# A change to a kernel

A Trainium2 kernel in Tile. Each change is traced through the code before it is run; then its result is given, and at the end why.

## The inputs

From the reference program:

~~~python
D_MODEL = 1024
BATCH = 1
SEQ = 1024
DEPTH = 1
DEC_BATCH = 1
DEC_SEQ = 32
PAST_LEN = 512
CHUNK = 64
HG_HEADS = 4
HG_DK = 128
HG_DV = 128
HG_QK_WIDTH = HG_HEADS * HG_DK
HG_WIDTH = HG_HEADS * HG_DV
ML_HEADS = 4
ML_DK = 128
ML_DV = 128
ML_QK_WIDTH = ML_HEADS * ML_DK
ML_WIDTH = ML_HEADS * ML_DV
XA_HEADS = 4
XA_DH = 128
XA_WIDTH = XA_HEADS * XA_DH
N_MEM = 256
N_BRANCH = 3
BRANCH_WIDTH = 512
D_FF = 2816
CONV_W = 3
NORM_EPS = 1e-6
IN_SPLITS = (HG_QK_WIDTH, HG_QK_WIDTH, HG_WIDTH, HG_WIDTH,
             ML_QK_WIDTH, ML_QK_WIDTH, ML_WIDTH, ML_WIDTH, ML_HEADS, ML_HEADS,
             XA_WIDTH, N_BRANCH * D_MODEL)
N_IN = (2 * HG_QK_WIDTH + 2 * HG_WIDTH + 2 * ML_QK_WIDTH + 2 * ML_WIDTH
        + 2 * ML_HEADS + XA_WIDTH + N_BRANCH * D_MODEL)
kernel_name = 'hgrn2_mlstm_memxattn_convffn_stream_step'
~~~

The reference program's inputs, by name, type and shape:

~~~text
x_prompt: float32 [1, 1024, 1024]
x_sample: float32 [1, 32, 1024]
state_hgrn: float32 [1, 1, 4, 128, 128]
state_mlstm_C: float32 [1, 1, 4, 128, 128]
state_mlstm_n: float32 [1, 1, 4, 128]
state_mlstm_m: float32 [1, 1, 4]
state_ffn_conv: float32 [1, 1, 2, 2816]
cache_mem_k: float32 [1, 1, 256, 4, 128]
cache_mem_v: float32 [1, 1, 256, 4, 128]
mem_prompt: float32 [1, 256, 1024]
norm1: float32 [1, 1024]
w_in: float32 [1, 1024, 7688]
b_in: float32 [1, 7688]
ml_fgate_bias: float32 [1, 4]
hg_lb_logits: float32 [2, 512]
hg_norm: float32 [1, 512]
ml_norm: float32 [1, 512]
mem_norm: float32 [1, 1024]
w_mem_kv: float32 [1, 1024, 1024]
w_branch: float32 [1, 3, 512, 1024]
w_out: float32 [1, 1024, 1024]
norm2: float32 [1, 1024]
w_up: float32 [1, 1024, 5632]
ffn_conv_w: float32 [1, 3, 2816]
ffn_conv_b: float32 [1, 2816]
w_down: float32 [1, 2816, 1024]
final_norm: float32 [1024]
~~~

## The kernel

This version passes the check below. Parts that the changes do not touch are left out, as marked.

~~~python
from contextlib import ExitStack
import numpy as np
import concourse.bass as bass
import concourse.tile as tile
from concourse import mybir
from concourse.masks import make_identity
from concourse._compat import with_exitstack
F32 = mybir.dt.float32
F32R = mybir.dt.float32r
U8 = mybir.dt.uint8
AF = mybir.ActivationFunctionType
ALU = mybir.AluOpType
AX = mybir.AxisListType
P = 128
D = 1024
KD = 8
TP = 1024
TS = 32
T = TP + TS
NG = 3
GW = T // NG
H = 4
DH = 128
NM = 256
FF = 2816
NF = FF // P
EPS = 1e-6
SCALE = float(np.float32(128 ** -0.5))
XSCALE = 128 ** -0.5
NEG = -1.0e30
LEVELS = (1, 2, 4, 8, 16, 32, 64)
NMASK = 5
CHUNKS = [(c * P, P) for c in range(8)] + [(TP, TS)]
KC = 2
C_BIN = 0
C_N1 = 60
C_MN = 68
C_N2 = 76
C_FN = 84
C_HGN = 92
C_MLN = 96
C_LB = 100
C_CW = 108
C_CB = C_CW + 3 * NF
C_CS = C_CB + NF
C_BIF = C_CS + 2 * NF
C_FGB = C_BIF + 1
C_SM = C_FGB + 1
NPAR = C_SM + 1
JW = 1170
NJ = 11
class Flow:
    def __init__(self):
        self.now, self.chains, self.done = 0.0, [], {}
    def start(self, gen, lat=0.0, need=None, key=None):
        self.chains.append([self.now + lat, need, gen, key])
        self.pump()
    def mark(self, key, lat=0.0):
        self.done[key] = self.now + lat
    def _ready(self, c):
        t = c[0]
        if c[1] is not None:
            if c[1] not in self.done:
                return None
            t = max(t, self.done[c[1]])
        return t
    def _step(self, c):
        try:
            cost, lat, need = next(c[2])
        except StopIteration:
            self.chains.remove(c)
            if c[3] is not None:
                self.done[c[3]] = self.now
            return
        self.now += cost
        c[0], c[1] = self.now + lat, need
    def pump(self):
        while True:
            for c in self.chains:
                t = self._ready(c)
                if t is not None and t <= self.now:
                    self._step(c)
                    break
            else:
                return
    def unit(self, cost):
        self.now += cost
        self.pump()
    def wait(self, *keys):
        for key in keys:
            while key not in self.done:
                ready = [t for t in (self._ready(c) for c in self.chains) if t is not None]
                self.now = max(self.now, min(ready))
                self.pump()
@with_exitstack
def stream_step(ctx: ExitStack, tc, I, O):
    nc = tc.nc
    V, S, G, PE = nc.vector, nc.scalar, nc.gpsimd, nc.tensor
    fl = Flow()
    cst = ctx.enter_context(tc.tile_pool(name="cst", bufs=1))
    wp = ctx.enter_context(tc.tile_pool(name="wp", bufs=3))
    xp = ctx.enter_context(tc.tile_pool(name="xp", bufs=3))
    op_ = ctx.enter_context(tc.tile_pool(name="op", bufs=4))
    jp = ctx.enter_context(tc.tile_pool(name="jp", bufs=NJ))
    mp = ctx.enter_context(tc.tile_pool(name="mp", bufs=2))
    dp = ctx.enter_context(tc.tile_pool(name="dp", bufs=1, space=bass.MemoryType.DRAM))
    pg = ctx.enter_context(tc.tile_pool(name="pg", bufs=2, space=bass.MemoryType.PSUM))
    pj = ctx.enter_context(tc.tile_pool(name="pj", bufs=6, space=bass.MemoryType.PSUM))
    def jt(name, w=JW, dt=F32):
        t = jp.tile([P, JW], dt, tag="J", name=name)
        return t[:, 0:w]
    def bank(name):
        return pj.tile([P, 512], F32, tag="pj", name=name)
    def gbank(name):
        return pg.tile([P, 512], F32, tag="pg", name=name)
    def gcols(g):
        return slice(g * GW, (g + 1) * GW)
    warm = cst.tile([P, 1], F32, name="warm")
    V.memset(warm, 1.0)
    S.activation(warm, warm, AF.Sqrt)
    ident = cst.tile([P, P], F32, name="ident")
    make_identity(nc, ident)
    par = cst.tile([P, NPAR], F32, name="par")
    ones2 = cst.tile([P, 2], F32, name="ones2")
    G.memset(ones2, 1.0)
    def col(i, n=1):
        return par[:, i:i + n]
    def rsqrt(ap, w, name, inv):
        a = mp.tile([P, 16], F32, tag="rsa", name=name + "a")[:, 0:w]
        y = mp.tile([P, 16], F32, tag="rsy", name=name + "y", bufs=3)[:, 0:w]
        t = mp.tile([P, 16], F32, tag="rst", name=name + "t")[:, 0:w]
        V.tensor_scalar(out=a, in0=ap, scalar1=inv, scalar2=EPS, op0=ALU.mult, op1=ALU.add)
        S.activation(t, a, AF.Sqrt)
        V.reciprocal(y, t)
        V.scalar_tensor_tensor(out=t, in0=y, scalar=-0.5, in1=y, op0=ALU.mult, op1=ALU.mult)
        V.tensor_tensor(out=t, in0=t, in1=a, op=ALU.mult)
        V.scalar_tensor_tensor(out=y, in0=t, scalar=1.5, in1=y, op0=ALU.add, op1=ALU.mult)
        return y
    staged = [0]
    def load_w(src, kt, n, name, parts=1):
        if staged[0] < 9 and staged[0] % 2:
            st = mp.tile([P, T], F32, tag="tot", name=name + "s", bufs=2)[:, 0:kt * n]
        else:
            st = wp.tile([P, KD * P], F32, tag="ws", name=name + "s", bufs=2)[:, 0:kt * n]
        staged[0] += 1
        nc.sync.dma_start(st, src)
        wh = wp.tile([P, KD * P], F32R, tag="wh", name=name + "h")[:, 0:kt * n]
        wl = wp.tile([P, KD * P], F32R, tag="wl", name=name + "l")[:, 0:kt * n]
        for i in range(parts):
            c = slice(i * kt * n // parts, (i + 1) * kt * n // parts)
            S.copy(wh[:, c], st[:, c])
            V.tensor_tensor(out=wl[:, c], in0=st[:, c], in1=wh[:, c].bitcast(F32), op=ALU.subtract)
        return (wh.rearrange("p (k n) -> p k n", n=n), wl.rearrange("p (k n) -> p k n", n=n))
    def mm3(out, pairs):
        n = len(pairs)
        for i, (lh, ll, rh, rl) in enumerate(pairs):
            PE.matmul(out, lh, rh, start=i == 0, stop=False)
            PE.matmul(out, lh, rl, start=False, stop=False)
            PE.matmul(out, ll, rh, start=False, stop=i == n - 1)
    def split(hi, lo, src):
        S.copy(hi, src)
        V.tensor_tensor(out=lo, in0=src, in1=hi.bitcast(F32), op=ALU.subtract)
    jobs = []
    def job(loads, run):
        jobs.append((loads, run))
    def run_jobs(first):
        pend = [first]
        for i, (loads, run) in enumerate(jobs):
            if not pend:
                pend.append([load_w(*x) for x in loads])
            cur = pend.pop(0)
            for n, _ in enumerate(run(cur)):
                if n == 0:
                    used = len(cur) + sum(len(p) for p in pend)
                    while (j := i + 1 + len(pend)) < len(jobs) and used + len(jobs[j][0]) <= 3:
                        pend.append([load_w(*x) for x in jobs[j][0]])
                        used += len(jobs[j][0])
    def row_stats(tiles, ns, name, junk):
        ss = mp.tile([P, 16], F32, tag="ssn", name=name + "ss", bufs=4)
        G.memset(ss, 1.0)
        for i, (t, n) in enumerate(zip(tiles, ns)):
            S.activation(junk(i)[:n], t[:n], AF.Square, accum_out=ss[:n, i:i + 1])
        return rsqrt(ss[:, 0:len(ns)], len(ns), name, 1.0 / D)
    mem_f = [jt(f"memf{i}", D).rearrange("p (k m) -> p k m", m=NM) for i in range(2)]
    mem_t = [jt(f"memt{i}", D) for i in range(2)]
    mh = [op_.tile([P, T], F32R, tag="oh", name=f"memh{i}")[:, 0:D].rearrange("p (k m) -> p k m", m=NM) for i in range(2)]
    ml = [op_.tile([P, T], F32R, tag="ol", name=f"meml{i}")[:, 0:D].rearrange("p (k m) -> p k m", m=NM) for i in range(2)]
    bbm = mp.tile([P, NM], F32, tag="kc", name="bbm", bufs=1)
    xns = [P, P, GW - 2 * P]
    x_t, x_y = [], []
    def start_loads():
        nc.sync.dma_start(mem_f[0], I["memT"][0])
        nc.scalar.dma_start(par, I["par"])
        first = [load_w(I["w_mem"][0], KD, P, "wm0", parts=2)]
        nc.scalar.dma_start(mem_f[1], I["memT"][1])
        for i in range(2):
            nc.gpsimd.dma_start(mem_t[i], I["mem"][i * P:(i + 1) * P])
        for k in range(KD):
            src, hi, lo = mem_f[k // 4][:, k % 4], mh[k // 4][:, k % 4], ml[k // 4][:, k % 4]
            S.activation(hi, src, AF.Copy, scale=col(C_MN + k))
            V.scalar_tensor_tensor(out=lo, in0=src, scalar=col(C_MN + k), in1=hi.bitcast(F32),
                                   op0=ALU.mult, op1=ALU.subtract)
        y = row_stats(mem_t, (P, P), "mem", lambda i: mem_t[i])
        return first, y
    def mem_bcast(y):
        ps = bank("membb")
        for i in range(2):
            PE.matmul(ps[:, i * P:(i + 1) * P], y[:, i:i + 1].broadcast_to([P, P]), ident, start=True, stop=True)
        S.copy(bbm, ps[:, 0:NM])
    def x_loads(g):
        tiles = []
        for i, n in enumerate(xns):
            t = jt(f"x{g}{i}", D)
            nc.gpsimd.dma_start(t[:n], I["x"][g * GW + i * P:g * GW + i * P + n])
            tiles.append(t)
        def junk(i):
            return op_.tile([P, T], F32R, tag="oh" if (3 * g + i) % 2 else "ol", name=f"xj{g}{i}").bitcast(F32)[:, 0:D]
        y = row_stats(tiles, xns, f"x{g}", junk)
        for i, n in enumerate(xns):
            (G if g else V).tensor_scalar(out=tiles[i][:n], in0=tiles[i][:n], scalar1=y[:n, i:i + 1], scalar2=None,
                                          op0=ALU.mult)
        x_t.append(tiles)
    def x_norm(g):
        for k in range(KD):
            ps = bank(f"n1{g}p{k}")
            o = 0
            for i, n in enumerate(xns):
                PE.transpose(ps[:, o:o + n], x_t[g][i][:n, k * P:(k + 1) * P], ident[:n, :n])
                o += n
            hi, lo = uh[g][:, k], ul[g][:, k]
            S.activation(hi, ps[:, 0:GW], AF.Copy, scale=col(C_N1 + k))
            V.scalar_tensor_tensor(out=lo, in0=ps[:, 0:GW], scalar=col(C_N1 + k), in1=hi.bitcast(F32),
                                   op0=ALU.mult, op1=ALU.subtract)
            yield 0.35, 0.5, None
    uh, ul = [], []
    for g in range(NG):
        a = xp.tile([P, KD, GW], F32R, tag="xh", name=f"uh{g}")
        b = xp.tile([P, KD, GW], F32R, tag="xl", name=f"ul{g}")
        uh.append(a)
        ul.append(b)
    kmh = jt("kmh", H * NM, F32R).rearrange("p (h m) -> p h m", h=H)
    kml = jt("kml", H * NM, F32R).rearrange("p (h m) -> p h m", h=H)
    vmh = jt("vmh", 2 * H * DH, F32R).rearrange("p (a v) -> p a v", a=2)
    vml = jt("vml", 2 * H * DH, F32R).rearrange("p (a v) -> p a v", a=2)
    def mem_tr(h, kv):
        pt = bank(f"pmt{h}").rearrange("p (a v) -> p a v", a=4)
        for a in range(2):
            PE.transpose(pt[:, a], kv[:, a * P:(a + 1) * P], ident)
        c = slice(h * P, (h + 1) * P)
        S.copy(vmh[:, :, c], pt[:, 0:2])
        V.tensor_tensor(out=vml[:, :, c], in0=pt[:, 0:2], in1=vmh[:, :, c].bitcast(F32), op=ALU.subtract)
        yield 0.3, 1.0, None
    def mem_job(i):
        h = i % H
        def run(ws):
            wh, wl = ws[0]
            ps = gbank(f"pm{i}")
            mm3(ps[:, 0:NM], [(wh[:, k], wl[:, k], mh[k // 4][:, k % 4], ml[k // 4][:, k % 4]) for k in range(KD)])
            if i == 0:
                mem_bcast(mem_y)
            kv = mp.tile([P, 2, NM], F32, tag="pe", name=f"kv{i}", bufs=3)[:, 0]
            V.tensor_tensor(out=kv, in0=ps[:, 0:NM], in1=bbm, op=ALU.mult)
            nc.scalar.dma_start(O["mem_k" if i < H else "mem_v"][:, h], kv)
            if i < H:
                S.copy(kmh[:, h], kv)
                V.tensor_tensor(out=kml[:, h], in0=kv, in1=kmh[:, h].bitcast(F32), op=ALU.subtract)
            else:
                fl.start(mem_tr(h, kv), 1.0)
            if i in (2, 4, 6):
                g = i // 2 - 1
                fl.start(x_norm(g), 4.0, key=f"u{g}")
            fl.unit(2.9)
            yield
        job([(I["w_mem"][i], KD, P, f"wm{i}")], run)
    first_w, mem_y = start_loads()
    for g in range(NG):
        x_loads(g)
    for i in range(2 * H):
        mem_job(i)
    masks = cst.tile([P, NMASK, 64], U8, name="masks")
    mneg = cst.tile([P, P], F32, name="mneg")
    outm = cst.tile([H, 2], F32, name="outm")
    ffo = cst.tile([P, NF, 4], F32, name="ffo")
    lb = cst.tile([P, 6, H], F32, name="lb")
    def load_consts(ws):
        mraw = jt("mraw", NMASK * 64).rearrange("p (l j) -> p l j", j=64)
        nc.gpsimd.dma_start(mraw, I["masks"])
        V.tensor_copy(masks, mraw)
        nc.gpsimd.dma_start(mneg, I["mneg"])
        l0 = col(C_LB, 8).rearrange("p (h r) -> p h r", r=2)
        V.tensor_tensor(out=lb[:, 0], in0=l0[:, :, 0], in1=l0[:, :, 1], op=ALU.max)
        V.tensor_tensor(out=lb[:, 1], in0=l0[:, :, 0], in1=lb[:, 0], op=ALU.subtract)
        V.tensor_tensor(out=lb[:, 2], in0=l0[:, :, 1], in1=lb[:, 0], op=ALU.subtract)
        S.activation(lb[:, 1:3], lb[:, 1:3], AF.Exp)
        V.tensor_tensor(out=lb[:, 3], in0=lb[:, 1], in1=lb[:, 2], op=ALU.add)
        V.reciprocal(lb[:, 3], lb[:, 3])
        V.tensor_tensor(out=lb[:, 4], in0=lb[:, 1], in1=lb[:, 3], op=ALU.mult)
        V.tensor_scalar(out=lb[:, 5], in0=lb[:, 4], scalar1=-1.0, scalar2=1.0, op0=ALU.mult, op1=ALU.add)
        return ()
    UNIT = 3.58
    def gemm(wsrc, name, evac, xs, kt=KD, m=P, after=None, need=(), before=None):
        def run(ws):
            wh, wl = ws[0]
            rh, rl = xs
            if before is not None:
                before()
            for g in range(NG):
                if need:
                    fl.wait(need[g])
                ps = gbank(f"{name}p{g}")
                mm3(ps[:m, 0:GW], [(wh[:, k], wl[:, k], rh[g][:, k], rl[g][:, k]) for k in range(kt)])
                evac(g, ps[:m, 0:GW], gcols(g))
                if g == NG - 1 and after is not None:
                    after()
                fl.unit(UNIT)
                yield
        job([(wsrc, kt, m, name)], run)
    UK = [f"u{g}" for g in range(NG)]
    def z(i, evac, after=None, before=None):
        gemm(I["w_in"][i], f"z{i}", evac, (uh, ul), after=after, need=UK, before=before)
    def evac_bias(t, i):
        return lambda g, ps, c: S.activation(t[0][:, c], ps, AF.Identity, bias=col(C_BIN + i))
    def silu_into(t, i):
        def ev(g, ps, c):
            sg = mp.tile([P, GW], F32, tag="sg", name=f"sg{i}_{g}")
            S.activation(sg, ps, AF.Sigmoid, bias=col(C_BIN + i))
            V.scalar_tensor_tensor(out=t[0][:, c], in0=ps, scalar=col(C_BIN + i), in1=sg, op0=ALU.add, op1=ALU.mult)
        return ev
    part = [dp.tile([P, KD, T], F32, name=f"part{i}") for i in range(2)]
    AHEAD = 3
    def merge(br, os_, step, res, keys, last_gate=None, hook=None):
        gts = [None] * KD
        def gate(j):
            i = 36 + br * KD + j
            def before():
                gts[j] = jt(f"gt{br}{j}", T)
            def ev(g, ps, c):
                S.activation(gts[j][:, c], ps, AF.Sigmoid, bias=col(C_BIN + i))
            z(i, ev, before=before, after=last_gate if j == KD - 1 else None)
        def proj(j):
            def run(ws):
                wh, wl = ws[0]
                fl.wait(*keys)
                gt = gts[j]
                if step:
                    old = jt(f"old{br}{j}", T)
                    nc.gpsimd.dma_start(old, part[step - 1][:, j, :])
                for g in range(NG):
                    c = gcols(g)
                    ps = bank(f"pb{br}{j}{g}")
                    mm3(ps[:, 0:GW], [(wh[:, k], wl[:, k], os_[k][0][:, c], os_[k][1][:, c]) for k in range(H)])
                    V.tensor_tensor(out=gt[:, c], in0=ps[:, 0:GW], in1=gt[:, c], op=ALU.mult)
                    if step:
                        V.tensor_tensor(out=old[:, c], in0=old[:, c], in1=gt[:, c], op=ALU.add)
                    if g == NG - 1:
                        if step < 2:
                            nc.gpsimd.dma_start(part[step][:, j, :], old if step else gt)
                        else:
                            res.append(old)
                    if hook is not None:
                        hook(j, g)
                    fl.unit(UNIT / 2)
                    yield
            job([(I["w_br"][br, j], H, P, f"wb{br}{j}")], run)
# ... lines 365 to 369 left out
    def otile(nm):
        return (op_.tile([P, T], F32R, tag="oh", name=nm + "h"), op_.tile([P, T], F32R, tag="ol", name=nm + "l"))
    xos = [None] * H
    xq = [None] * H
    def xq_job(h):
        nm = f"x{h}"
        def before():
            kc = mp.tile([P, NM], F32, tag="kc", name=nm + "kc", bufs=1)
            nc.gpsimd.dma_start(kc, I["cache_k"][:, h])
            vc = mp.tile([P, 2, DH], F32, tag="vc", name=nm + "vc", bufs=1)
            nc.gpsimd.dma_start(vc, I["cache_v"][:, h * DH:(h + 1) * DH].rearrange("(a p) v -> p a v", p=P))
            qs = mp.tile([P, TS], F32, tag="qs", name=nm + "qs")
            xq[h] = (jt(nm + "qh", T, F32R), jt(nm + "ql", T, F32R), qs, kc, vc)
            xos[h] = otile(f"xo{h}")
        def ev(g, ps, c):
            qh, ql, qs = xq[h][0:3]
            S.activation(qh[:, c], ps, AF.Identity, bias=col(C_BIN + 32 + h))
            V.scalar_tensor_tensor(out=ql[:, c], in0=ps, scalar=col(C_BIN + 32 + h), in1=qh[:, c].bitcast(F32),
                                   op0=ALU.add, op1=ALU.subtract)
            if g == NG - 1:
                S.activation(qs, ps[:, GW - TS:GW], AF.Identity, bias=col(C_BIN + 32 + h))
        z(32 + h, ev, before=before, after=lambda: fl.mark(f"xq{h}", UNIT + 1.5))
    def attend(h, pr):
        qh, ql, qs, kc, vc = xq[h]
        oh, ol = xos[h]
        cs = CHUNKS[2 * pr:2 * pr + 2]
        n = cs[0][1]
        nc_ = len(cs)
        w = nc_ * n
        nm = f"x{h}{pr}"
        plb = bank(nm + "l")
        pl = plb.rearrange("p (a m) -> p a m", a=2)
        for i, (t0, _) in enumerate(cs):
            if pr < 4:
                c = slice(t0, t0 + n)
                PE.matmul(pl[:, i], qh[:, c], kmh[:, h], start=True, stop=False)
                PE.matmul(pl[:, i], qh[:, c], kml[:, h], start=False, stop=False)
                PE.matmul(pl[:, i], ql[:, c], kmh[:, h], start=False, stop=True)
            else:
                PE.matmul(pl[:n, i], qs, kc, start=True, stop=True)
        st = mp.tile([P, 4, 2], F32, tag="xst", name=nm + "st", bufs=4)
        V.reduce_max(out=st[:n, 0, 0:nc_], in_=pl[:n, 0:nc_], axis=AX.X)
        V.tensor_scalar(out=st[:n, 1, 0:nc_], in0=st[:n, 0, 0:nc_], scalar1=-XSCALE, scalar2=None, op0=ALU.mult)
        pe = mp.tile([P, 2, NM], F32, tag="pe", name=nm + "pe", bufs=3)
        for i in range(nc_):
            S.activation(pe[:n, i], pl[:n, i], AF.Exp, bias=st[:n, 1, i:i + 1], scale=XSCALE,
                         accum_out=st[:n, 2, i:i + 1])
        V.reciprocal(st[:n, 3, 0:nc_], st[:n, 2, 0:nc_])
        for i in range(nc_):
            V.tensor_scalar(out=pe[:n, i], in0=pe[:n, i], scalar1=st[:n, 3, i:i + 1], scalar2=None, op0=ALU.mult)
        yield 0.36 * nc_, 4.5, None
        tp = bank(nm + "t").rearrange("p (a t) -> p a t", a=2)
        for i in range(nc_):
            for a in range(2):
                PE.transpose(tp[:, a, i * P:i * P + n], pe[:n, i, a * P:(a + 1) * P], ident[:n, :n])
        pt = mp.tile([P, T], F32R, tag="tot", name=nm + "pt", bufs=2)
        if pr < 4:
            th = pt[:, 0:512].rearrange("p (a t) -> p a t", a=2)
            tl = pt[:, 512:1024].rearrange("p (a t) -> p a t", a=2)
            split(th, tl, tp)
        else:
            tf = pt.bitcast(F32)[:, 0:2 * n].rearrange("p (a t) -> p a t", a=2)
            S.copy(tf, tp[:, :, 0:n])
        yield 0.43, 2.2, None
        po = plb
        if pr < 4:
            hc = slice(h * P, (h + 1) * P)
            mm3(po[:, 0:w], [(vmh[:, a, hc], vml[:, a, hc], th[:, a], tl[:, a]) for a in range(2)])
        else:
            for a in range(2):
                PE.matmul(po[:, 0:w], vc[:, a], tf[:, a], start=a == 0, stop=a == 1)
        c = slice(cs[0][0], cs[0][0] + w)
        split(oh[:, c], ol[:, c], po[:, 0:w])
        yield 0.8, 1.5, None
    def attend_lane(lane):
        todo = [(h, pr) for h in range(H) for pr in range(5)]
        for h, pr in todo[lane::3]:
            yield 0.0, 0.0, f"xq{h}"
            yield from attend(h, pr)
    def start_attention():
        for lane in range(3):
            fl.start(attend_lane(lane), 0.0, key=f"xl{lane}")
    for h in range(H):
        xq_job(h)
    merge(2, xos, 0, None, [f"xl{i}" for i in range(3)])
    GROUPS = [CHUNKS[0:4], CHUNKS[4:8], CHUNKS[8:9]]
    def to_tokens(src, nm, evac):
        for gi, grp in enumerate(GROUPS):
            ps = bank(f"{nm}{gi}").rearrange("p (a d) -> p a d", a=4)
            n = grp[0][1]
            for i, (t0, _) in enumerate(grp):
                PE.transpose(ps[:n, i], src[:, t0:t0 + n], ident)
            evac(4 * gi, len(grp), n, ps[:n, 0:len(grp)])
    def finish(rows, gate, gcol, nm, os_, h):
        oh, ol = os_[h] = otile(nm)
        for gi, grp in enumerate(GROUPS):
            ps = bank(f"{nm}f{gi}")
            n = grp[0][1]
            w = n * len(grp)
            for i in range(len(grp)):
                PE.transpose(ps[:, i * n:(i + 1) * n], rows[:n, 4 * gi + i, 0:P], ident[:n, :n])
            c = slice(grp[0][0], grp[0][0] + w)
            V.scalar_tensor_tensor(out=gate[:, c], in0=ps[:, 0:w], scalar=gcol, in1=gate[:, c],
                                   op0=ALU.mult, op1=ALU.mult)
            split(oh[:, c], ol[:, c], gate[:, c])
    hos = [None] * H
    def hgrn_head(h):
        nm = f"h{h}"
        f, k, q, vf, gate = [None], [None], [None], [None], [None]
        def alloc(t, n):
            def go():
                t[0] = jt(nm + n, T)
            return go
        def ev_f(g, ps, c):
            S.activation(f[0][:, c], ps, AF.Sigmoid, bias=col(C_BIN + 4 + h))
            if g == 0:
                alloc(k, "k")()
            V.tensor_scalar(out=f[0][:, c], in0=f[0][:, c], scalar1=lb[:, 5, h:h + 1], scalar2=lb[:, 4, h:h + 1],
                            op0=ALU.mult, op1=ALU.add)
            V.tensor_scalar(out=k[0][:, c], in0=f[0][:, c], scalar1=-1.0, scalar2=1.0, op0=ALU.mult, op1=ALU.add)
        def chain():
            yield from hgrn_chain(h, nm, f[0], k[0], q[0], vf, gate)
        z(4 + h, ev_f, before=alloc(f, "f"))
        z(h, silu_into(q, h), before=alloc(q, "q"), after=lambda: fl.start(chain(), UNIT + 4.0, key=f"ho{h}"))
        z(8 + h, evac_bias(vf, 8 + h), before=alloc(vf, "vf"), after=lambda: fl.mark(nm + "vf", UNIT + 1.2))
        z(12 + h, silu_into(gate, 12 + h), before=alloc(gate, "g"), after=lambda: fl.mark(nm + "g", UNIT + 1.6))
    def hgrn_chain(h, nm, f, k, q, vf, gate):
        qk = jt(nm + "qk", T)
        G.tensor_tensor(out=qk, in0=q, in1=k, op=ALU.mult)
        V.tensor_tensor(out=q, in0=q, in1=f, op=ALU.mult)
# ... lines 500 to 502 left out
        tw = mp.tile([P, T], F32, tag="tot", name=nm + "tot", bufs=2)
        o = 0
        pss = bank(nm + "ps")
        yield 0.0, 1.5, None
        for li, b in enumerate(LEVELS):
            pl = bank(f"{nm}l{li}")
            for c in range(8):
                rhs = q[:, c * P:(c + 1) * P].rearrange("p (n two b) -> p n two b", two=2, b=b)[:, :, 1, :]
                if b < 32:
                    PE.matmul(pl[:, c * 64:(c + 1) * 64], k[:, c * P:(c + 1) * P], rhs, start=True, stop=True)
                else:
                    lhs = kp[:, c * 64:(c + 1) * 64] if b == 32 else k[:, c * P:c * P + 64]
                    PE.matmul(pl[:64, c * 64:(c + 1) * 64], lhs, rhs, start=True, stop=True)
            samp = b <= TS // 2
            if samp:
                rhs = q[:, TP:T].rearrange("p (n two b) -> p n two b", two=2, b=b)[:, :, 1, :]
                PE.matmul(pss[:TS, li * 16:(li + 1) * 16], k[:, TP:T], rhs, start=True, stop=True)
            n = (T if samp else TP) // (2 * b)
            w = n * 2 * b
            tv = tot[:, 0:2 * n].rearrange("p (n two) -> p n two", two=2)
            qv = q[:, 0:w].rearrange("p (n two b) -> p n two b", two=2, b=b)
            kv = k[:, 0:w].rearrange("p (n two b) -> p n two b", two=2, b=b)
            V.tensor_tensor(out=qv[:, :, 1, :], in0=qv[:, :, 1, :],
                            in1=tv[:, :, 0:1].broadcast_to([P, n, b]), op=ALU.mult)
            V.tensor_tensor(out=kv[:, :, 0, :], in0=kv[:, :, 0, :],
                            in1=tv[:, :, 1:2].broadcast_to([P, n, b]), op=ALU.mult)
            if b == 16:
                kp = f[:, 0:512]
                S.copy(kp.rearrange("p (n b) -> p n b", b=32),
                       k[:, 0:TP].rearrange("p (n two b) -> p n two b", two=2, b=32)[:, :, 0, :])
            nt = tw[:, o:o + n]
# ... lines 534 to 538 left out
            if b < 32:
                dst = sc[:, 0:8].rearrange("p a (n two b) -> p a n two b", two=2, b=b)[:, :, :, 1, :]
                V.copy_predicated(dst, masks[:, li].rearrange("p (n b) -> p n b", b=b).unsqueeze(1)
                                  .broadcast_to([P, 8, 64 // b, b]), pl.rearrange("p (a n b) -> p a n b", a=8, b=b))
            else:
                for n_ in range(64 // b):
                    S.copy(sc[2 * n_ * b:(2 * n_ + 1) * b, 0:8, (2 * n_ + 1) * b:(2 * n_ + 2) * b],
                           pl[n_ * b:(n_ + 1) * b].rearrange("p (a n b) -> p a n b", a=8, b=b)[:, :, n_])
            if samp:
# ... lines 548 to 552 left out
        vt = jt(nm + "vt", 9 * P).rearrange("p (a t) -> p a t", a=9)
        to_tokens(vf[0], nm + "v", lambda c0, m, n, ps: S.copy(vt[:n, c0:c0 + m], ps))
        dg = bank(nm + "dg")
        dgs = mp.tile([P, 16], F32, tag="dgs", name=nm + "dgs")
        for c, (t0, n) in enumerate(CHUNKS):
            PE.matmul(dg[:n, 2 * c:2 * c + 2], qk[:, t0:t0 + n], ones2, start=True, stop=True)
        dgv = dg[:, 0:18].rearrange("p (c two) -> p c two", two=2)
        S.copy(dgs[:, 0:8], dgv[:, 0:8, 0])
        S.copy(dgs[:TS, 8:9], dgv[:TS, 8, 0:1])
        kt = jt(nm + "kt", 9 * P).rearrange("p (a t) -> p a t", a=9)
        to_tokens(k, nm + "kT", lambda c0, m, n, ps: S.copy(kt[:n, c0:c0 + m], ps))
        s0 = mp.tile([P, 130], F32, tag="s0", name=nm + "s0", bufs=1)[:, 0:DH]
        nc.gpsimd.dma_start(s0, I["state_h"][:, h])
        yield 3.8, 1.5, None
        st = jt(nm + "st", 9 * P).rearrange("p (a t) -> p a t", a=9)
        for gi, grp in enumerate(GROUPS):
            n = grp[0][1]
            kv = bank(f"{nm}kv{gi}").rearrange("p (a t) -> p a t", a=4)
            for i, (t0, _) in enumerate(grp):
                c = 4 * gi + i
                PE.matmul(kv[:, i], kt[:n, c], vt[:n, c], start=True, stop=True)
            for i, (t0, _) in enumerate(grp):
                c = 4 * gi + i
                if c == 0:
                    S.copy(st[:, 0], kv[:, 0])
                else:
                    prev = s0 if c == 8 else st[:, c - 1]
                    dec = tsam if c == 8 else tot[:, c:c + 1]
                    V.scalar_tensor_tensor(out=st[:, c], in0=prev, scalar=dec, in1=kv[:, i],
                                           op0=ALU.mult, op1=ALU.add)
        nc.gpsimd.dma_start(O["hgrn"][0, h], st[:, 7])
        nc.gpsimd.dma_start(O["hgrn"][1, h], st[:, 8])
        yield 2.0, 3.5, None
        ot = jt(nm + "ot", 9 * P).rearrange("p (a t) -> p a t", a=9)
        ss = mp.tile([P, 16], F32, tag="ssh", name=nm + "ss")
        G.memset(ss, 1.0)
        jk = mp.tile([P, P], F32, tag="jk", name=nm + "jk", bufs=1)
        for gi, grp in enumerate(GROUPS):
            n = grp[0][1]
            po = bank(f"{nm}po{gi}").rearrange("p (a t) -> p a t", a=4)
            for i, (t0, _) in enumerate(grp):
                c = 4 * gi + i
                PE.matmul(po[:n, i], sc[:n, c, 0:n], vt[:n, c], start=True, stop=c == 0)
                if c:
                    prev = s0 if c == 8 else st[:, c - 1]
                    PE.matmul(po[:n, i], q[:, t0:t0 + n], prev, start=False, stop=True)
            for i, (t0, _) in enumerate(grp):
                c = 4 * gi + i
                V.scalar_tensor_tensor(out=ot[:n, c], in0=vt[:n, c], scalar=dgs[:n, c:c + 1], in1=po[:n, i],
                                       op0=ALU.mult, op1=ALU.add)
                S.activation(jk[:n], ot[:n, c], AF.Square, accum_out=ss[:n, c:c + 1])
        y = rsqrt(ss[:, 0:9], 9, nm, 1.0 / DH)
        V.tensor_tensor(out=ot[:, 0:8], in0=ot[:, 0:8], in1=y[:, 0:8].unsqueeze(2).broadcast_to([P, 8, P]), op=ALU.mult)
        V.tensor_scalar(out=ot[:TS, 8], in0=ot[:TS, 8], scalar1=y[:TS, 8:9], scalar2=None, op0=ALU.mult)
        yield 3.7, 8.0, nm + "g"
# ... lines 608 to 611 left out
    rt = cst.tile([P, 9, 3, H], F32, name="rt")
    asel = cst.tile([H, 16], F32, name="asel")
    rd_d = dp.tile([H, T], F32, name="rd_d")
    ad_d = dp.tile([H, 16], F32, name="ad_d")
    dec = cst.tile([P, H, 16], F32, name="dec")
    fb = cst.tile([H, 1], F32, name="fb")
    rws = {}
    def rows_before():
        for n in ("mif", "mt1"):
            rws[n] = jt(n, T)
        V.tensor_tensor(out=fb, in0=par[32:36, C_BIF:C_BIF + 1], in1=par[32:36, C_FGB:C_FGB + 1], op=ALU.add)
    def ev_if(g, ps, c):
        S.activation(rws["mif"][:H, c], ps[0:H], AF.Identity, bias=par[0:H, C_BIF:C_BIF + 1])
        S.activation(rws["mt1"][:H, c], ps[32:32 + H], AF.Identity, bias=fb)
        for n, o in (("mif", 64), ("mt1", 96)):
            V.tensor_tensor(out=rws[n][:H, c], in0=rws[n][:H, c], in1=ps[o:o + H], op=ALU.add)
    def mlstm_rows():
        mr, t2, rrj, rows = (jt(n, T) for n in ("mr", "mt2", "rr", "rows"))
# ... lines 630 to 633 left out
        S.activation(e, e, AF.Exp, scale=-1.0)
        S.activation(e, e, AF.Ln, bias=1.0)
        V.scalar_tensor_tensor(out=x, in0=x, scalar=0.0, in1=e, op0=ALU.min, op1=ALU.subtract)
# ... lines 637 to 640 left out
        b = rr
        V.tensor_tensor_scan(out=b, data0=e, data1=lf, initial=0.0, op0=ALU.mult, op1=ALU.add)
        V.tensor_tensor_scan(out=m[:, 0:TP], data0=lf[:, 0:TP], data1=i_[:, 0:TP], initial=0.0,
                             op0=ALU.add, op1=ALU.max)
        V.tensor_tensor_scan(out=m[:, TP:T], data0=lf[:, TP:T], data1=i_[:, TP:T],
                             initial=par[0:H, C_SM:C_SM + 1], op0=ALU.add, op1=ALU.max)
        V.tensor_copy(outm[:, 0:1], m[:, TP - 1:TP])
        V.tensor_copy(outm[:, 1:2], m[:, T - 1:T])
        nc.gpsimd.dma_start(O["m"], outm)
        V.tensor_tensor(out=rows[0:H], in0=i_, in1=b, op=ALU.subtract)
        V.tensor_tensor(out=rr, in0=b, in1=m, op=ALU.subtract)
        nc.gpsimd.dma_start(rd_d, rr)
        r3 = rr[:, 0:TP].rearrange("p (c t) -> p c t", t=P)
        m3 = m[:, 0:TP].rearrange("p (c t) -> p c t", t=P)
        e3 = e[:, 0:TP].rearrange("p (c t) -> p c t", t=P)
        V.tensor_copy(e[:, 0:P], rr[:, 0:P])
        V.tensor_tensor(out=e3[:, 1:8], in0=r3[:, 1:8], in1=m3[:, 0:7, P - 1:P].broadcast_to([H, 7, P]), op=ALU.add)
        V.tensor_scalar(out=e[:, TP:T], in0=rr[:, TP:T], scalar1=par[0:H, C_SM:C_SM + 1], scalar2=None, op0=ALU.add)
        S.activation(rows[32:32 + H], e, AF.Exp)
        S.activation(rows[64:64 + H], m, AF.Exp, scale=-1.0)
# ... lines 661 to 663 left out
        V.memset(asel[:, 9:16], 0.0)
        nc.gpsimd.dma_start(ad_d, asel)
        nc.gpsimd.dma_start(dec, ad_d.unsqueeze(0).broadcast_to([P, H, 16]))
        yield 0.0, 28.0, None
# ... lines 668 to 677 left out
    def wif_job():
        def run(ws):
            w, wl = ws[0]
            rows_before()
            S.copy(w[:, :, 64:100], wl[:, :, 64:100])
            for g in range(NG):
                fl.wait(UK[g])
                ps = gbank(f"wifp{g}")
                for k in range(KD):
                    wide = (ps[:100, 0:GW], w[:, k, 0:100], uh[g][:, k])
                    part_ = (ps[:64, 0:GW], w[:, k, 0:64], ul[g][:, k])
                    for i, (o, l, r) in enumerate((wide, part_) if k < KD - 1 else (part_, wide)):
                        PE.matmul(o, l, r, start=k == 0 and i == 0, stop=k == KD - 1 and i == 1)
                ev_if(g, ps[:, 0:GW], gcols(g))
                if g == NG - 1:
                    fl.start(mlstm_rows(), UNIT + 1.0, key="rows")
                fl.unit(2.4)
                yield
# ... lines 696 to 699 left out
    def mlstm_head(h):
        nm = f"m{h}"
        kf, q, vf, gate, rb, c0 = [None], [None], [None], [None], [None], [None]
        def alloc(t, n):
            def go():
                t[0] = jt(nm + n, T)
            return go
        def first():
            fl.wait("rows")
            rb[0] = jt(nm + "rb", T)
            nc.gpsimd.dma_start(rb[0], rd_d[h:h + 1, :].broadcast_to([P, T]))
            c0[0] = mp.tile([P, 130], F32, tag="s0", name=nm + "c0", bufs=1)
            nc.gpsimd.dma_start(c0[0], I["state_c"][:, h])
            kf[0] = jt(nm + "k", T)
        def ev_k(g, ps, c):
            V.tensor_scalar(out=kf[0][:, c], in0=ps, scalar1=col(C_BIN + 20 + h), scalar2=SCALE,
                            op0=ALU.add, op1=ALU.mult)
        def chain():
            yield from mlstm_chain(h, nm, kf[0], q[0], vf, gate, rb[0], c0[0])
# ... lines 719 to 724 left out
    def mlstm_chain(h, nm, kf, q, vf, gate, rb, c0):
        wt = jt(nm + "w", 9 * P).rearrange("p (a t) -> p a t", a=9)
        kt = jt(nm + "kt", 9 * P).rearrange("p (a t) -> p a t", a=9)
        wk = mp.tile([P, 16], F32, tag="dgs", name=nm + "wk")[:, 0:9].unsqueeze(2)
# ... lines 729 to 747 left out
        def evk(c0, m, n, ps):
            V.tensor_tensor(out=kt[:n, c0:c0 + m], in0=ps, in1=wk[:n, c0:c0 + m].broadcast_to([n, m, P]), op=ALU.mult)
# ... lines 750 to 775 left out
        ss = mp.tile([P, 16], F32, tag="ssh", name=nm + "ss")
        G.memset(ss, 1.0)
        jk = mp.tile([P, P], F32, tag="jk", name=nm + "jk", bufs=1)
# ... lines 779 to 790 left out
        rd = mp.tile([P, 16], F32, tag="rd", name=nm + "rd")[:, 0:9]
        V.scalar_tensor_tensor(out=rd, in0=nt[:, :, P], scalar=-1.0, in1=nt[:, :, P], op0=ALU.mult, op1=ALU.max)
        V.tensor_tensor(out=rd, in0=rd, in1=rt[:, :, 2, h], op=ALU.max)
        V.reciprocal(rd, rd)
        V.tensor_tensor(out=ss[:, 0:9], in0=ss[:, 0:9], in1=rd, op=ALU.mult)
        V.tensor_tensor(out=ss[:, 0:9], in0=ss[:, 0:9], in1=rd, op=ALU.mult)
        y = rsqrt(ss[:, 0:9], 9, nm, 1.0 / DH)
        V.tensor_tensor(out=y, in0=y, in1=rd, op=ALU.mult)
        V.tensor_tensor(out=nt[:, 0:8, 0:P], in0=nt[:, 0:8, 0:P], in1=y[:, 0:8].unsqueeze(2).broadcast_to([P, 8, P]),
                        op=ALU.mult)
        V.tensor_scalar(out=nt[:TS, 8, 0:P], in0=nt[:TS, 8, 0:P], scalar1=y[:TS, 8:9], scalar2=None, op0=ALU.mult)
# ... lines 802 to 807 left out
    def msplit(j, g):
        split(gh[g][:, j], gl[g][:, j], merged[j][:, gcols(g)])
    def last_gate():
        for g in range(NG):
            a = xp.tile([P, KD, GW], F32R, tag="xh", name=f"mgh{g}")
            b = xp.tile([P, KD, GW], F32R, tag="xl", name=f"mgl{g}")
            gh.append(a)
            gl.append(b)
        for j in range(len(merged)):
            for g in range(NG):
                msplit(j, g)
    def merge_hook(j, g):
        if gh and g == NG - 1:
            for g_ in range(NG):
                msplit(j, g_)
    merge(1, mos, 2, merged, [f"mo{h}" for h in range(H)], last_gate=last_gate, hook=merge_hook)
    SUB = [(0, P), (P, P), (2 * P, GW - 2 * P)]
    sqs = []
    def add_sq(j, g):
        c = gcols(g)
        sq = sqs[0][:, c]
        if j == 0:
            S.activation(sq, acc[j][:, c], AF.Square)
        else:
            t = mp.tile([P, GW], F32, tag="sg", name=f"sqt{j}{g}")
            S.activation(t, acc[j][:, c], AF.Square)
            V.tensor_tensor(out=sq, in0=sq, in1=t, op=ALU.add)
    def group_rstd(g, nm):
        sq = sqs[0][:, gcols(g)]
        ps = bank(nm + "s")
        rs = mp.tile([P, 4], F32, tag="grs", name=nm + "rs")
# ... lines 839 to 850 left out
    def norm2(g):
        bb = yield from group_rstd(g, f"n2{g}")
        a = xp.tile([P, KD, GW], F32R, tag="xh", name=f"u2h{g}")
        b = xp.tile([P, KD, GW], F32R, tag="xl", name=f"u2l{g}")
        for j in range(KD):
            t = mp.tile([P, GW], F32, tag="sg", name=f"u2t{j}{g}")
            V.scalar_tensor_tensor(out=t, in0=acc[j][:, gcols(g)], scalar=col(C_N2 + j), in1=bb,
                                   op0=ALU.mult, op1=ALU.mult)
            split(a[:, j], b[:, j], t)
        u2h[g], u2l[g] = a, b
        yield 0.65, 7.5, None
    def wout_mm(j, g, w):
        c = gcols(g)
        ps = bank(f"po{j}{g}")
        mm3(ps[:, 0:GW], [(w[0][:, k], w[1][:, k], gh[g][:, k], gl[g][:, k]) for k in range(KD)])
        V.tensor_tensor(out=acc[j][:, c], in0=acc[j][:, c], in1=ps[:, 0:GW], op=ALU.add)
        add_sq(j, g)
    def wout_job(js):
        def run(ws):
            if js[0] == 0:
                sqs.append(mp.tile([P, T], F32, tag="tot", name="sq", bufs=2))
            for j in js:
                t = jt(f"acc{j}", T)
                nc.gpsimd.dma_start(t, I["xT"][j])
                acc.append(t)
            for g in range(NG):
                for i, j in enumerate(js):
                    wout_mm(j, g, ws[i])
                    if j == KD - 1:
                        fl.start(norm2(g), UNIT + 2.5, key=f"v{g}")
                    fl.unit(UNIT)
                    yield
# ... lines 883 to 886 left out
    W_ = TP + 2
# ... lines 888 to 901 left out
        V.tensor_scalar(out=cv, in0=cb[:, o:o + n], scalar1=col(C_CW + i), scalar2=col(C_CB + i),
                        op0=ALU.mult, op1=ALU.add)
# ... lines 904 to 907 left out
    def up_alloc(i):
        cb = cbs[i] = jt(f"cb{i}", W_ + 2 + TS)
        G.memset(cb[:, 0:2], 0.0)
        G.tensor_copy(cb[:, W_:W_ + 2], col(C_CS + 2 * i, 2))
    def up(i):
        gemm(I["w_up"][i], f"ug{i}", lambda g, ps, c: up_evac(i, g, ps), (u2h, u2l),
             before=lambda: up_alloc(i))
    def up_first():
        def run(ws):
            for i in (0, 1):
                up_alloc(i)
            for gs in ((0, 1), (2,)):
                for i in (0, 1):
                    for g in gs:
                        fl.wait(f"v{g}")
                        ps = gbank(f"ug{i}p{g}")
                        mm3(ps[:, 0:GW], [(ws[i][0][:, k], ws[i][1][:, k], u2h[g][:, k], u2l[g][:, k])
                                          for k in range(KD)])
                        up_evac(i, g, ps[:, 0:GW])
                        fl.unit(UNIT)
                        yield
        job([(I["w_up"][i], KD, P, f"ug{i}") for i in (0, 1)], run)
    def value(i):
        def ev(g, ps, c):
            cb, cv = cbs[i], cvs[i]
            if g < 2:
                V.tensor_tensor(out=cb[:, c], in0=ps, in1=cv[:, c], op=ALU.mult)
            else:
                V.tensor_tensor(out=cb[:, g * GW:TP], in0=ps[:, 0:GW - TS], in1=cv[:, g * GW:TP], op=ALU.mult)
                V.tensor_tensor(out=cb[:, TP:T], in0=ps[:, GW - TS:GW], in1=cv[:, W_:W_ + TS], op=ALU.mult)
        def after():
            hms[i] = otile(f"fh{i}")
            split(hms[i][0], hms[i][1], cbs[i][:, 0:T])
        gemm(I["w_up"][NF + i], f"uv{i}", ev, (u2h, u2l), after=after)
    def final_norm(g):
        bb = yield from group_rstd(g, f"fn{g}")
        for j in range(KD):
            V.scalar_tensor_tensor(out=acc[j][:, gcols(g)], in0=acc[j][:, gcols(g)], scalar=col(C_FN + j), in1=bb,
                                   op0=ALU.mult, op1=ALU.mult)
            nc.sync.dma_start(O["y"][j][:, gcols(g)], acc[j][:, gcols(g)])
        yield 0.65, 0.0, None
    def down(i0):
        last = i0 + KC >= NF
        def one(ws, j, g):
            c = gcols(g)
            ps = bank(f"pd{i0}_{j}_{g}")
            mm3(ps[:, 0:GW], [(w[0][:, j], w[1][:, j], hms[i0 + a][0][:, c], hms[i0 + a][1][:, c])
                              for a, w in enumerate(ws)])
            V.tensor_tensor(out=acc[j][:, c], in0=acc[j][:, c], in1=ps[:, 0:GW], op=ALU.add)
        def run(ws):
            if last:
                nc.gpsimd.dma_start(O["ffc"], ffo)
                sqs[0] = mp.tile([P, T], F32, tag="tot", name="sq2", bufs=2)
                for g in range(NG):
                    for j in range(KD):
                        one(ws, j, g)
                        add_sq(j, g)
                        fl.unit(UNIT / 4)
                        yield
                    fl.start(final_norm(g), 2.5, key=f"fn{g}")
                fl.wait(*[f"fn{g}" for g in range(NG)])
            else:
                for j in range(KD):
                    for g in range(NG):
                        one(ws, j, g)
                        fl.unit(UNIT / 4)
                        yield
# ... lines 975 to 986 left out
def _consts():
    masks = np.zeros((P, NMASK, 64), np.float32)
    s = np.arange(P)[:, None]
    for li, b in enumerate(LEVELS[:NMASK]):
        j = np.arange(64)[None, :]
        m = ((s // (2 * b) == j // b) & (s % (2 * b) < b)).astype(np.float32)
        masks[:, li, :] = m
    t = np.arange(P)
    mneg = np.where(t[:, None] > t[None, :], np.float32(NEG), np.float32(0.0)).astype(np.float32)
    return masks, mneg
def _tiles(w, n=P):
    k, m = w.shape
    return np.ascontiguousarray(w.reshape(k // P, P, m // n, n).transpose(2, 1, 0, 3).reshape(m // n, P, (k // P) * n))
def _cols(v):
    return v.reshape(-1, P).T
def kernel(**inputs):
# ... lines 1003 to 1013 left out
    par = np.zeros((P, NPAR), f)
# ... lines 1015 to 1049 left out
    arrays, I, O = {}, {}, {}
    for k, v in ins.items():
        v = np.ascontiguousarray(v)
        arrays[f"in_{k}"] = v
        I[k] = nc.dram_tensor(f"in_{k}", v.shape, mybir.dt.from_np(v.dtype), kind="ExternalInput").ap()
    for k, s in outs.items():
        O[k] = nc.dram_tensor(f"out_{k}", s, F32, kind="ExternalOutput").ap()
# ... lines 1057 to 1063 left out
    def c_(v):
        return np.ascontiguousarray(v)
# ... lines 1066 to 1072 left out
~~~

## The check

Each version is built for the chip and then run in the instruction-level simulator with its race detector on. The run must end, and the outputs must be finite and agree with the reference within bounds. A version can fail by a data race, a semaphore race, a deadlock, NaN or inf, wrong values, a read of memory that it has not written, or a refusal by the build. The simulator fills memory that was never written with NaN and refuses most reads of bytes that still belong to an earlier tile. Tile gives a tile its slot at its first write; tiles of one tag take their slots in the order in which the code first writes them, while other ready work may be reordered; a deadlock over slots is found when the kernel is built. The race detector takes semaphore waits and drains, with what follows from them, as order. Queue order serves between TensorE's matmuls and transposes, except in the row-tile case below; on another engine it does not order a compute instruction's write after an earlier compute instruction's read, whatever the distance. It also counts as data races, when nothing orders them, two engines on one PSUM bank and 32-partition quadrant, reads included; two matmuls from different row tiles of one tiling mode into one bank and quadrant; and two Pool instructions in which different Q7 cores both read or both write the same 16 partitions, the cores being counted from each operand's start partition. A wait on an engine's compute instruction covers its earlier compute instructions. Most reads of SBUF or PSUM bytes last written under another tensor's name are refused, padding included.

## Change 1, to the kernel above

~~~diff
--- before.py
+++ after.py
@@ -121,20 +121,24 @@
     ident = cst.tile([P, P], F32, name="ident")
     make_identity(nc, ident)
     par = cst.tile([P, NPAR], F32, name="par")
+    ones = cst.tile([P, P], F32, name="ones")
+    G.memset(ones, 1.0)
     ones2 = cst.tile([P, 2], F32, name="ones2")
     G.memset(ones2, 1.0)
     def col(i, n=1):
         return par[:, i:i + n]
-    def rsqrt(ap, w, name, inv):
-        a = mp.tile([P, 16], F32, tag="rsa", name=name + "a")[:, 0:w]
-        y = mp.tile([P, 16], F32, tag="rsy", name=name + "y", bufs=3)[:, 0:w]
-        t = mp.tile([P, 16], F32, tag="rst", name=name + "t")[:, 0:w]
+    def rsqrt_into(ap, y, a, t, inv):
         V.tensor_scalar(out=a, in0=ap, scalar1=inv, scalar2=EPS, op0=ALU.mult, op1=ALU.add)
         S.activation(t, a, AF.Sqrt)
         V.reciprocal(y, t)
         V.scalar_tensor_tensor(out=t, in0=y, scalar=-0.5, in1=y, op0=ALU.mult, op1=ALU.mult)
         V.tensor_tensor(out=t, in0=t, in1=a, op=ALU.mult)
         V.scalar_tensor_tensor(out=y, in0=t, scalar=1.5, in1=y, op0=ALU.add, op1=ALU.mult)
+    def rsqrt(ap, w, name, inv):
+        a = mp.tile([P, 16], F32, tag="rsa", name=name + "a")[:, 0:w]
+        y = mp.tile([P, 16], F32, tag="rsy", name=name + "y", bufs=3)[:, 0:w]
+        t = mp.tile([P, 16], F32, tag="rst", name=name + "t")[:, 0:w]
+        rsqrt_into(ap, y, a, t, inv)
         return y
     staged = [0]
     def load_w(src, kt, n, name, parts=1):
@@ -175,56 +179,53 @@
                     while (j := i + 1 + len(pend)) < len(jobs) and used + len(jobs[j][0]) <= 3:
                         pend.append([load_w(*x) for x in jobs[j][0]])
                         used += len(jobs[j][0])
-    def row_stats(tiles, ns, name, junk):
-        ss = mp.tile([P, 16], F32, tag="ssn", name=name + "ss", bufs=4)
-        G.memset(ss, 1.0)
-        for i, (t, n) in enumerate(zip(tiles, ns)):
-            S.activation(junk(i)[:n], t[:n], AF.Square, accum_out=ss[:n, i:i + 1])
-        return rsqrt(ss[:, 0:len(ns)], len(ns), name, 1.0 / D)
-    mem_f = [jt(f"memf{i}", D).rearrange("p (k m) -> p k m", m=NM) for i in range(2)]
-    mem_t = [jt(f"memt{i}", D) for i in range(2)]
+    mem_f = [jt(f"memf{i}", D) for i in range(2)]
+    mem_s = [jt(f"mems{i}", D) for i in range(2)]
     mh = [op_.tile([P, T], F32R, tag="oh", name=f"memh{i}")[:, 0:D].rearrange("p (k m) -> p k m", m=NM) for i in range(2)]
     ml = [op_.tile([P, T], F32R, tag="ol", name=f"meml{i}")[:, 0:D].rearrange("p (k m) -> p k m", m=NM) for i in range(2)]
     bbm = mp.tile([P, NM], F32, tag="kc", name="bbm", bufs=1)
-    xns = [P, P, GW - 2 * P]
-    x_t, x_y = [], []
+    XN = [P, P, GW - 2 * P]
+    x_t = [[None] * len(XN) for _ in range(NG)]
     def start_loads():
+        nc.scalar.dma_start(par, I["par"])
         nc.sync.dma_start(mem_f[0], I["memT"][0])
-        nc.scalar.dma_start(par, I["par"])
         first = [load_w(I["w_mem"][0], KD, P, "wm0", parts=2)]
-        nc.scalar.dma_start(mem_f[1], I["memT"][1])
-        for i in range(2):
-            nc.gpsimd.dma_start(mem_t[i], I["mem"][i * P:(i + 1) * P])
+        nc.sync.dma_start(mem_f[1], I["memT"][1])
         for k in range(KD):
-            src, hi, lo = mem_f[k // 4][:, k % 4], mh[k // 4][:, k % 4], ml[k // 4][:, k % 4]
+            src = mem_f[k // 4].rearrange("p (k m) -> p k m", m=NM)[:, k % 4]
+            hi, lo = mh[k // 4][:, k % 4], ml[k // 4][:, k % 4]
             S.activation(hi, src, AF.Copy, scale=col(C_MN + k))
             V.scalar_tensor_tensor(out=lo, in0=src, scalar=col(C_MN + k), in1=hi.bitcast(F32),
                                    op0=ALU.mult, op1=ALU.subtract)
-        y = row_stats(mem_t, (P, P), "mem", lambda i: mem_t[i])
-        return first, y
-    def mem_bcast(y):
+        for i in range(2):
+            G.tensor_tensor(out=mem_s[i], in0=mem_f[i], in1=mem_f[i], op=ALU.mult)
+        sq = mem_s[0]
+        G.tensor_tensor(out=sq, in0=sq, in1=mem_s[1], op=ALU.add)
+        for w in (D // 2, D // 4):
+            G.tensor_tensor(out=sq[:, 0:w], in0=sq[:, 0:w], in1=sq[:, w:2 * w], op=ALU.add)
+        return first
+    def mem_rstd():
         ps = bank("membb")
-        for i in range(2):
-            PE.matmul(ps[:, i * P:(i + 1) * P], y[:, i:i + 1].broadcast_to([P, P]), ident, start=True, stop=True)
-        S.copy(bbm, ps[:, 0:NM])
-    def x_loads(g):
-        tiles = []
-        for i, n in enumerate(xns):
-            t = jt(f"x{g}{i}", D)
-            nc.gpsimd.dma_start(t[:n], I["x"][g * GW + i * P:g * GW + i * P + n])
-            tiles.append(t)
-        def junk(i):
-            return op_.tile([P, T], F32R, tag="oh" if (3 * g + i) % 2 else "ol", name=f"xj{g}{i}").bitcast(F32)[:, 0:D]
-        y = row_stats(tiles, xns, f"x{g}", junk)
-        for i, n in enumerate(xns):
-            (G if g else V).tensor_scalar(out=tiles[i][:n], in0=tiles[i][:n], scalar1=y[:n, i:i + 1], scalar2=None,
-                                          op0=ALU.mult)
-        x_t.append(tiles)
+        PE.matmul(ps[:, 0:NM], ones, mem_s[0][:, 0:NM], start=True, stop=True)
+        t = [mp.tile([P, GW], F32, tag="sg", name=f"memr{i}") for i in range(2)]
+        rsqrt_into(ps[:, 0:NM], bbm, t[0][:, 0:NM], t[1][:, 0:NM], 1.0 / D)
+    def x_load(g, i):
+        x_t[g][i] = jt(f"x{g}{i}", D)
+        nc.sync.dma_start(x_t[g][i][:XN[i]], I["x"][g * GW + i * P:g * GW + i * P + XN[i]])
+    def x_scale(g):
+        ss = mp.tile([P, 16], F32, tag="ssn", name=f"x{g}ss", bufs=3)
+        G.memset(ss, 1.0)
+        for i, n in enumerate(XN):
+            junk = op_.tile([P, T], F32R, tag="oh" if (3 * g + i) % 2 else "ol", name=f"xj{g}{i}").bitcast(F32)
+            S.activation(junk[:n, 0:D], x_t[g][i][:n], AF.Square, accum_out=ss[:n, i:i + 1])
+        y = rsqrt(ss[:, 0:3], 3, f"x{g}", 1.0 / D)
+        for i, n in enumerate(XN):
+            V.tensor_scalar(out=x_t[g][i][:n], in0=x_t[g][i][:n], scalar1=y[:n, i:i + 1], scalar2=None, op0=ALU.mult)
     def x_norm(g):
         for k in range(KD):
             ps = bank(f"n1{g}p{k}")
             o = 0
-            for i, n in enumerate(xns):
+            for i, n in enumerate(XN):
                 PE.transpose(ps[:, o:o + n], x_t[g][i][:n, k * P:(k + 1) * P], ident[:n, :n])
                 o += n
             hi, lo = uh[g][:, k], ul[g][:, k]
@@ -254,10 +255,8 @@
         h = i % H
         def run(ws):
             wh, wl = ws[0]
-            ps = gbank(f"pm{i}")
+            ps = bank(f"pm{i}")
             mm3(ps[:, 0:NM], [(wh[:, k], wl[:, k], mh[k // 4][:, k % 4], ml[k // 4][:, k % 4]) for k in range(KD)])
-            if i == 0:
-                mem_bcast(mem_y)
             kv = mp.tile([P, 2, NM], F32, tag="pe", name=f"kv{i}", bufs=3)[:, 0]
             V.tensor_tensor(out=kv, in0=ps[:, 0:NM], in1=bbm, op=ALU.mult)
             nc.scalar.dma_start(O["mem_k" if i < H else "mem_v"][:, h], kv)
@@ -266,15 +265,18 @@
                 V.tensor_tensor(out=kml[:, h], in0=kv, in1=kmh[:, h].bitcast(F32), op=ALU.subtract)
             else:
                 fl.start(mem_tr(h, kv), 1.0)
-            if i in (2, 4, 6):
-                g = i // 2 - 1
-                fl.start(x_norm(g), 4.0, key=f"u{g}")
+            for g, j in XL.get(i, ()):
+                x_load(g, j)
+            if i in XS:
+                x_scale(XS[i])
+                fl.start(x_norm(XS[i]), 5.0, key=f"u{XS[i]}")
             fl.unit(2.9)
             yield
         job([(I["w_mem"][i], KD, P, f"wm{i}")], run)
-    first_w, mem_y = start_loads()
-    for g in range(NG):
-        x_loads(g)
+    first_w = start_loads()
+    mem_rstd()
+    XL = {0: [(0, 0)], 1: [(0, 1), (0, 2)], 3: [(1, 0)], 4: [(1, 1), (1, 2)], 6: [(2, 0)], 7: [(2, 1), (2, 2)]}
+    XS = {3: 0, 6: 1, 7: 2}
     for i in range(2 * H):
         mem_job(i)
     masks = cst.tile([P, NMASK, 64], U8, name="masks")
~~~

### Trace

1. The diff, in order.
- A new `cst` tile `ones` [128,128], set by `G.memset`.
- `rsqrt` is split into `rsqrt_into` plus a wrapper; same instructions.
- `row_stats` and `mem_t` go; `mem_s` (two "J" tiles) comes; `mem_f` is now 2-D.
- `start_loads`: `par` first, `mem_f[1]` on the sync queue, squares and adds on GpSimd.
- `mem_rstd`: one matmul into a "pj" bank, two "sg" tiles, result into `bbm` (tag "kc").
- `x_load` on the sync queue and `x_scale` on ScalarE/VectorE replace `x_loads`; "ssn" gets `bufs=3`.
- `mem_job` takes `bank` ("pj", 6 slots) in place of `gbank`, and calls loads and scales by `XL`, `XS`.

2. Do the memory statistics equal the old ones? `mem_f[i]` is `p (k m)` with 4 k of 256 columns. `mem_s[0] + mem_s[1]` gives k+(k+4) in four blocks. For w=512, blocks 0,1 add blocks 2,3. For w=256, block 0 adds block 1. Columns 0:256 then hold the sum over all 8 k. `PE.matmul(ps[:, 0:NM], ones, mem_s[0][:, 0:NM], start=True, stop=True)` sums over 128 partitions and repeats the result on every partition: 256 fp32, half a bank. `inv` is 1/1024, and the squares use raw `mem_f`, not the gain-scaled copy. `bbm` holds the per-token rstd along the free axis, as `kv` needs.

3. Operands. Both matmul operands are F32 SBUF tiles, written in full by `G.memset(ones, 1.0)` and the Pool adds. The first instruction of `rsqrt_into` reads `ps` as its single PSUM input on VectorE; the Trainium skill, "PSUM — Partial Sum Buffer", allows one PSUM tensor input there. No other engine reads that bank. GpSimd touches SBUF only. All Pool operands start at partition 0 with 128 partitions, so core k handles partitions 16k to 16k+15 in every instruction, and the cross-core rule is not met. The adds write `0:w` and read `0:w` and `w:2w`: exact in-place plus a disjoint range. `a` and `t` are the two "sg" slots (`mp` has `bufs=2`), both live together and each written before it is read; two fit.

4. `bbm` is now written by `V.reciprocal(y, t)` in `mem_rstd()`, traced before any job. The eight `kv` multiplies read it later. The next "kc" tile is `kc` in `xq_job`, after job 7. `ones` adds 512 bytes per partition, and "ssn" drops one slot.

5. Every group: are loads traced before the scale? Group 0 loads in jobs 0, 1 and scales in job 3. Group 1 loads in 3, 4 and scales in 6. Group 2 loads in 6, 7 and scales in 7, where the `XL` loop precedes `if i in XS`. Rows: g=2, i=2 is 704+256=960 to 960+96=1056=T. `ss[:, 0:3]` rows 96:128 of column 2 hold the memset 1.0, so `rsqrt` reads written bytes.

6. "J" slots, 11. First writes in trace order: memf0, memf1, mems0, mems1 (4). After `mem_rstd` all four are releasable, with nothing later needed. Job 0: `kmh`, `kml`, x00 (3 live). Job 1: x01, x02 (5). Job 3: x10 (6). Job 4: x11, x12, then `vmh`, `vml` by `mem_tr` (10). Job 6: x20. Job 7: x21, x22. The count is 13 unless group 0's tiles are freed, which needs `x_norm(0)` traced and runnable.

7. Flow clock. Jobs 0 to 2 end at now=8.7. Job 3 starts `x_norm(0)` ready at 13.7 and ends at 11.6. Job 4 starts `mem_tr` ready at 12.6; the unit brings 14.5. The pump steps k=0 (now 14.85, next at 15.35), then `mem_tr` (15.15), then finds nothing ready. Job 5: `mem_tr` ready 16.15, unit 18.05; k=1 (18.4), job 4's chain ends at no cost, `mem_tr` (18.7), and k=2 is due 18.9, not ready. Job 6: `fl.start(mem_tr, 1.0)` pumps at 18.7 with nothing ready. Then x20 is loaded as the 11th live tile. `x_norm(1)` is ready at 23.7; unit 21.6; k=2 (21.95), `mem_tr` (22.25). Job 7: k=3 is due 22.45, not ready at 22.25. So `x_load(2, 1)` and `x_load(2, 2)` are traced with only k=0..2 of `x_norm(0)` traced, and 11 slots held: kmh, kml, vmh, vml, x00 to x02, x10 to x12, x20.

8. Is that a cycle? x21 waits for a "J" release. The first candidates are x00 to x02, released after the k=7 transposes of `x_norm(0)`. Those come later in the trace, partly in job 7's unit and the rest by `fl.wait("u0")`. They need the scaled group 0 tiles (done in job 3), "pj" banks, and `uh[0]`, `ul[0]` (tags "xh", "xl", 3 slots, 3 tiles). None depends on x21 by data. Slots are given in first-write order per tag, and other ready work may be reordered, so the transposes can move ahead of the waiting load, provided their own tags are not queued behind something that waits on x21.

9. The tag queues in front of `x_norm(0)` k=3..7. "pj": earlier first writes are membb, pm0 to pm7, n10p0 to n10p2, pmt0 to pmt2. Each pm needs weights `wm{i}`; `wm7` is traced during job 5, before x21 (traced in job 7), and each is released by the `kv` multiply. "pe" has 3 slots: kv7 follows kv4 to kv6, freed by their `mem_tr`. Later "pj" tiles interleave: pmt3 (needs kv7), n11p* (needs x1 scaled in job 6, junk tiles xj10 to xj12 in "oh"/"ol"). Those tags have 4 slots, 2 each held by `mh`, `ml` until pm7; junk tiles have one write and are released at once, so they cycle. n12p* is ready at job 7's start time plus 5: 22.25+5=27.25.

10. Could an n12 bank precede n10p7 in "pj" order? Job 7's unit: 25.15. k0=3 (25.5), `mem_tr` (25.8), n11p0 (26.15), k0=4 (due 26.0; 26.5); n11p1 is due 26.65, so the pump stops. `load_consts` returns no steps. The next job, `z(32)`, runs `before()` and `fl.wait("u0")`: now 26.65, n11p1 (27.0), k0=5 due 27.0 (27.35 if the float compare passes, otherwise after a wait step to that time). Then k0=6 is due 27.85, n11p2 is due 27.5, and `x_norm(2)` is due 27.25 ≤ 27.35: n12p0 is traced now, before n10p6 and n10p7.

11. The cycle. n12p0 is first written by `PE.transpose` of `x_t[2][0]`, which `x_scale(2)` scales with `y` from `ss[:, 0:3]`, which needs the Squares of x21 and x22. x21 needs a "J" slot. x00 to x02 are released only after n10p7's transposes. n10p6 and n10p7 are "pj" tiles first written after n12p0 by the per-tag order. Other holders: x10 to x12 wait for n11p7, later still; x20 waits for n12p7; kmh, kml, vmh, vml live through attention. No "J" slot can free. The margin: even if k0=6 slipped ahead, k0=7 comes at least 0.85 later, past 27.25. The jobs between job 7 and `xq_job(0)` depend on lines 365 to 369 and 975 to 986, which are left out; `merge(2, ...)` is queued after the `xq_job` calls, and the printed `load_consts` adds no clock.

12. Weighing. Values, operands and space close in steps 2 to 5. The slot cycle of step 11 follows from the trace order and holds on every schedule under the stated first-write order: 13 "J" tiles against 11, tied through "pj". The build should report a deadlock over slots before any simulation. The remaining doubt is an unseen job that advances the clock differently; a pump still interleaves the three chains in the same way.

Verdict before the run: it deadlocks (chance of passing: 10 in 100).

### Result

The version deadlocked.

~~~text
DeadlockException: Deadlock detected!
Tile x1vc_807 (needed by I-808, InstDMACopy from kernel.py::382) is waiting for a slot of tag 'vc' of pool 'mp' (bufs=1); all of that tag's slots are held by x0vc_608.
Tile h1s0_3974 (needed by I-3975, InstDMACopy from kernel.py::567) is waiting for a slot of tag 's0' of pool 'mp' (bufs=1); all of that tag's slots are held by h0s0_3387.
Tile h2ss_4708 (needed by I-4709, InstMemset from kernel.py::590) is waiting for a slot of tag 'ssh' of pool 'mp' (bufs=2); all of that tag's slots are held by h0ss_3476, h1ss_4064.
Tile n22rs_10638 (needed by I-10639, InstMemset from kernel.py::841) is waiting for a slot of tag 'grs' of pool 'mp' (bufs=2); all of that tag's slots are held by n20rs_10392, n21rs_10505.
Tile x21_535 (needed by I-536, InstDMACopy from kernel.py::214) is waiting for a slot of tag 'J' of pool 'jp' (bufs=11); all of that tag's slots are held by kmh_109, kml_110, vmh_111, vml_112, x00_198, x01_242, x02_244, x10_318, x11_374, x12_376, x20_468.
Tile x1kc_805 (needed by I-806, InstDMACopy from kernel.py::380) is waiting for a slot of tag 'kc' of pool 'mp' (bufs=1); all of that tag's slots are held by x0kc_606.
Tile z53s_1245 (needed by I-1246, InstDMACopy from kernel.py::150) is waiting for a slot of tag 'ws' of pool 'wp' (bufs=2); all of that tag's slots are held by z35s_889, z52s_1059.
Tile z35h_891 (needed by I-893, InstTensorCopy from kernel.py::155) is waiting for a slot of tag 'wh' of pool 'wp' (bufs=3); all of that tag's slots are held by z32h_503, z33h_590, z34h_710.
If the tiles on a line above must be live at the same time, raise bufs= for their tag or give some of them another tag.
  line 1059, in kernel: with tile.TileContext(nc) as tc:
~~~

## Trying a fix

Step 11 found it: x21_535 waits for tag 'J' (bufs=11), held by the eleven tiles named there, x00_198, x01_242 and x02_244 among them. The repair must put every `x_norm(0)` bank ahead of `x_norm(2)`'s; chaining the groups where they start does so.

~~~diff
--- before.py
+++ after.py
@@ -270,5 +270,5 @@
             if i in XS:
                 x_scale(XS[i])
-                fl.start(x_norm(XS[i]), 5.0, key=f"u{XS[i]}")
+                fl.start(x_norm(XS[i]), 5.0, need=f"u{XS[i] - 1}" if XS[i] else None, key=f"u{XS[i]}")
             fl.unit(2.9)
             yield
~~~

All eight n10 banks now precede n11 and n12 in the 'pj' order, and need neither x21 nor x22. They free three 'J' slots; x21, x22 and `mraw` take them, and `qh`, `ql` follow as `mraw` and group 1 leave. `z(32)` waits for u2 before attention starts, so no attention bank comes between. The risk is a left-out job that takes a tile earlier, or a second fault in the new statistics or loads that the build stop hid. Chance of passing: 85 in 100.

The patched version passed the check.

The pass confirms that chaining the groups ends the slot cycle, though the patched version was not run on a chip. It cures the fault, but adds more order than the cycle asks for and gives up the interleaving of the three `x_norm` chains. The "must" in the try is too strong: separate slots for x21 and x22, if SBUF has room for them, would also break this cycle. `mraw`'s place in the forecast rests on left-out lines. Not run: holding group 2 alone behind u0.

## Why change 1 failed

The rule comes from the check: tiles of one tag are first written in code order, so a reader that would free a slot can be held behind a tile of another tag that itself waits for that slot.

In the passing kernel all nine x tiles were loaded before `kmh`; behind the four `mem_f` and `mem_t` tiles, the last two of the nine needed slots that those freed.

On a chip. The build stops while the instructions are being ordered, so no program exists and nothing reaches a chip.

The trace in hindsight. Steps 6, 7 and 11 decided it.

Step 10 misorders the pump: "`mem_tr` (25.8), n11p0 (26.15)". `x_norm(1)` stands earlier in the chain list, so n11p0 ends at 25.85, then `mem_tr` at 26.15. "n11p1 is due 26.65, so the pump stops": it is due 26.35 and runs in that pump, which stops at 26.85. "n11p2 is due 27.5": 27.35. n12p0 still precedes n10p6.

Steps 10 and 11 rested on left-out lines for the job after job 7, and the message names no "pj" tile. The patched version changes only when the `x_norm` chains start and passes, which bears out the "pj" link.

To carry over. When first writes are moved among the tiles of one pool tag, count the live tiles at each first write against `bufs`. Where the count exceeds it, check that the readers that free a slot are not held, by data or through the first-write order of any tag, behind work that needs the waiting tile.
